# A change to a kernel

A Trainium2 kernel in raw Bass. Each change is traced through the code before it is run; then its result is given, and at the end why.

## The inputs

From the reference program:

~~~python
D_MODEL = 2048
BATCH = 1
SEQ = 256
DEPTH = 2
HEAD_DIM = 128
ATTN_WIDTH = D_MODEL // 2
N_Q_HEADS = ATTN_WIDTH // HEAD_DIM
N_KV_HEADS = max(1, N_Q_HEADS // 4)
GQA_GROUP = N_Q_HEADS // N_KV_HEADS
KV_WIDTH = N_KV_HEADS * HEAD_DIM
WINDOW = 128
BLOCK = 128
GMLP_WIDTH = D_MODEL - ATTN_WIDTH
GMLP_HEAD_DIM = 128
N_GMLP_HEADS = GMLP_WIDTH // GMLP_HEAD_DIM
CHUNK = 128
IN_WIDTH = ATTN_WIDTH + 2 * KV_WIDTH + 2 * GMLP_WIDTH
D_FF = 5632
CONV_WIDTH = 3
ROPE_THETA = 10000.0
EPS = 1e-6
MASK_VALUE = -1e30
DEPTH_2 = 1
ATTN_HEAD_DIM = 64
D_ATTN = D_MODEL // 2
N_ATTN_HEADS = D_ATTN // ATTN_HEAD_DIM
ROT_DIM = ATTN_HEAD_DIM // 4
ROPE_THETA_2 = 500000.0
DILATED_PATTERNS = ((128, 1), (512, 4), (2048, 16))
ATTN_BLOCK = 128
SSM_HEAD_DIM = 64
D_SSM = D_MODEL // 2
N_SSM_HEADS = D_SSM // SSM_HEAD_DIM
SSM_GROUPS = 4
SSM_STATE = 128
CONV_WIDTH_2 = 4
SSD_CHUNK = 128
D_CONV = D_SSM + 2 * SSM_GROUPS * SSM_STATE
DT_MIN = 1e-3
DT_MAX = 1e-1
D_MIX = D_ATTN + D_SSM
def setup_inputs(seed=0):
    out = dict(first_inputs(seed))
    for name, value in second_inputs(seed + 1).items():
        if name != "x":
            out[name + "_2"] = value
    return out
def setup_inputs(seed=0):
    import zlib
    import numpy as np
    out = dict(_drawn_inputs(seed))
    spreads = {}
    factors = {'q_norm_g': 7.435,
     'k_norm_g': 7.569,
     'sink': 8.0,
     'sgu_ln_g': 8.0,
     'sgu_ln_b': 8.0,
     'b_s': 6.525,
     'attn_out_g': 4.281,
     'sgu_out_g': 4.956,
     'norm2_g': 4.859,
     'conv_b': 8.0,
     'g_mix_2': 3.328,
     'g_q_2': 8.0,
     'g_k_2': 8.0,
     'g_attn_out_2': 6.392,
     'conv_b_2': 4.388,
     'd_skip_2': 18.049,
     'g_ssm_out_2': 6.296,
     'g_cross_2': 8.0,
     'g_mem_2': 8.0,
     'g_cq_2': 8.0,
     'g_ck_2': 8.0,
     'g_mlp_2': 12.584}
    for name, (base, spread) in spreads.items():
        noise = np.random.default_rng([zlib.crc32(name.encode()), seed]).standard_normal(out[name].shape)
        drawn = base * np.exp(spread * noise) if base else spread * noise
        out[name] = jnp.asarray(drawn.astype(out[name].dtype))
    for name, factor in factors.items():
        out[name] = (out[name] * factor).astype(out[name].dtype)
    return out
~~~

## The kernel

This version passes the check below. Parts that the changes do not touch are left out, as marked.

~~~python
import math
from contextlib import ExitStack, contextmanager
import numpy as np
import concourse.bass as bass
from concourse import mybir
F32 = mybir.dt.float32
F32R = mybir.dt.float32r
I32 = mybir.dt.int32
ALU = mybir.AluOpType
ACT = mybir.ActivationFunctionType
AX_X = mybir.AxisListType.X
P = 128
T = 256
TB = T // P
D = 2048
KC = D // P
LAYERS = 2
# ... lines 18 to 27 left out
Q2, K2, V2, XBC2, Z2 = 0, 8, 16, 24, 40
# ... lines 29 to 36 left out
LAYER_PIECES = IN1 + KC + BLOCKS1 * (UP1 + DOWN)
P_IN, P_OUT, P_FF = 0, IN1, IN1 + KC
P_IN2 = LAYERS * LAYER_PIECES
P_OUT2 = P_IN2 + IN2
# ... lines 41 to 58 left out
TWO_PI += (2 * math.pi - sum(TWO_PI),)
PI32 = 3.1415925
NORMS = 1
SQUARED, SUMMED = 4, 3
PREPS = 3 * KC
W_IN2 = 0
W_KV = W_IN2 + IN2 - XBC2
W_CQ = W_KV + CROSS_HEADS
W_CV = W_CQ + CROSS_HEADS
W_END = W_CV + CROSS_HEADS
LAYER_SUMS = 8 + 4 * BLOCKS1
S_OUT2 = LAYERS * LAYER_SUMS + 1
S_CO = S_OUT2 + 8
S_FF2 = S_CO + 4
S_END = S_FF2 + 4 * BLOCKS2
UPS2 = LAYERS * (BLOCKS1 - 1)
UPC2 = 2 * LAYERS * BLOCKS1
def build(nc, x, xT, weights, wdt, params1, params2, consts, consts1, conv_rows, ln_rows, gain_rows, mix_rows, w_s, b_s, mem, positions, out):
    ctx = ExitStack()
    with ctx:
        sem = lambda name: ctx.enter_context(nc.semaphore(name))
        place = {"at": nc.sbuf_base + (-nc.sbuf_base) % 32}
        def at(name, shape, dt, offset):
            return nc.alloc_sbuf_tensor_at(name, [P, *shape], dt, offset=offset)
        def fixed(name, shape, dt=F32):
            t = at(name, shape, dt, place["at"])
            place["at"] += -(-4 * int(np.prod(shape)) // 32) * 32
            return t
        w_hi = fixed("w_hi", [W_SLOTS, PIECE], F32R)
        w_lo = fixed("w_lo", [W_SLOTS, PIECE], F32R)
        w_raw = at("w_raw", [W_SLOTS, PIECE], F32, place["at"] - 4 * W_SLOTS * PIECE)
        xs = fixed("x_stream", [TB, D])
        AA = place["at"]
        act_hi = fixed("act_hi", [KC, T], F32R)
        act_lo = fixed("act_lo", [KC, T], F32R)
        HA = place["at"]
        h_hi = fixed("h_hi", [2, 4, T], F32R)
        h_lo = fixed("h_lo", [2, 4, T], F32R)
        AR = place["at"]
        assert place["at"] == AR
        arena = fixed("arena", [IN2, T])
        SQ = place["at"]
        sqa = fixed("square_sums", [2, T])
        sqt = fixed("squares", [2, T])
        bst = fixed("b_s_sb", [P])
        soft = fixed("softmax_small", [2, 6, 8])
        factors = fixed("factors", [2, T])
        nrm, rstd = factors[:, 0], factors[:, 1]
        ms = fixed("mean_square", [T])
        root = fixed("root", [T])
        tmp = fixed("newton", [T])
        cst = fixed("consts_sb", [NK])
        cs2 = fixed("cos_sin_2", [2, T])
        prm2 = fixed("params2_sb", [NP2 + 1])
        tk = fixed("token_factors", [4, 8])
        sst = fixed("x_square_sums", [TB, 4])
        mix_row = fixed("mix_row_sb", [NR])
        pos_sb = fixed("pos_sb", [TB], I32)
# ... lines 117 to 122 stand in the diff
        wst = at("w_s_sb", [8, P], F32, AR + 37 * KB)
        prm1 = at("params1_sb", [LAYERS * NP1 + KC], F32, AR + 41 * KB)
        assert 4 * (LAYERS * NP1 + KC) <= KB
        gr = at("gate_tokens", [TB, 512], F32, AA)
        ur = at("up_tokens", [TB, 512], F32, AA + 4 * KB)
        prev = [at(n, [TB, 512], F32, AA + (8 + 4 * i) * KB) for i, n in enumerate(("gate_prev", "up_prev"))]
        next_ = [at(n, [TB, 512], F32, AA + (16 + 4 * i) * KB) for i, n in enumerate(("gate_next", "up_next"))]
        ga = at("gate_conv", [4, T], F32, AA + 8 * KB)
        ua = at("up_conv", [4, T], F32, AA + 12 * KB)
        hm = at("hidden", [4, T], F32, AA + 16 * KB)
        gs = at("gate_silu", [4, T], F32, SQ)
        uf = at("up_features", [4, T], F32, AA)
        x_fm = at("x_features", [KC, T], F32, HA)
        sq_x = at("sq_x", [KC, T], F32, AR + 16 * KB)
        wdt_sb = at("wdt_sb", [KC * SSM_HEADS], F32, HA + 4 * KB)
        wdt_hi = at("wdt_hi", [KC * SSM_HEADS + 112], F32R, HA + 5 * KB)
        wdt_lo = at("wdt_lo", [KC * SSM_HEADS + 112], F32R, HA + 6 * KB + 512)
        x_sq = cs2[:].rearrange("p a t -> p (a t)")
        r_x, r_a, r_s, r_xx = tk[:, 3, 0:2], tk[:, 3, 2:4], tk[:, 3, 4:6], tk[:, 3, 6:8]
        SK = place["at"]
        fixed("side", [10, T])
        rows = [at(n, [4, 512], F32, o) for n, o in (("gate_rows", AA + 24 * KB), ("up_rows", SK))]
        pt1 = at("pt1", [TB, 4, T], F32, SK)
        kvt = at("key_value_tokens", [TB, 512], F32, AR + 42 * KB)
        qt = [at(f"query_tokens{g}", [TB, 512], F32, AR + (G1 + 4 * g) * KB) for g in range(2)]
        qr = [at(f"roped_queries{g}", [TB, 512], F32, AR + (U1 + 4 * g) * KB) for g in range(2)]
        head_sq = at("head_squares", [20, P], F32, HA)
        tables = [at("query_tables", [2, TB, P], F32, AR + 46 * KB)]
        gain_sb = at("gain_rows_sb", [4, P], F32, AR + V1 * KB)
        gv = at("gate_values", [TB, 1024], F32, AR + G1 * KB)
# ... lines 153 to 155 left out
        gsm = fixed("gate_sums", [4, TB])
# ... lines 157 to 160 left out
        qf2 = fixed("query_factors", [4, HEADS2 * TB])
# ... lines 162 to 166 left out
        dtf = fixed("dt_biased", [T])
        arow = fixed("a_rows", [T])
        dtt = fixed("dt_tokens", [2, TB, SSM_HEADS])
        nat = fixed("neg_a_tokens", [TB, SSM_HEADS])
        a_terms = fixed("a_terms", [T], F32R)
        picks = fixed("row_picks", [SSM_HEADS], F32R)
        dta = at("dt_a_columns", [TB, 3, 32], F32, HA + 12 * KB)
        qk_tok = [at(f"qk_tokens{g}", [TB, 512], F32, AR + (XBC2 + 4 * g) * KB) for g in range(4)]
# ... lines 175 to 187 left out
        cbm = at("cbm", [SSM_GROUPS, 3 * P], F32, AR + (XBC2 + 8) * KB)
# ... lines 189 to 196 left out
        ps = ctx.enter_context(nc.psum_tensor("ps", [P, 8, 512], F32))
# ... lines 198 to 219 left out
        acc_done = sem("acc_done")
        acc_free = sem("acc_free")
# ... lines 222 to 299 left out
        def _(sp):
# ... lines 301 to 311 left out
            with sp.Fori(1, PIECES // W_SLOTS) as i:
                for s in range(W_SLOTS):
                    piece = weights[sp.snap(W_SLOTS * i + s)]
                    sp.wait_ge(acc_done, W_SLOTS * i + (s + 1 - W_SLOTS))
# ... lines 316 to 323 left out
        def _(pool):
# ... lines 325 to 333 left out
            def add_squares(squared, summed, i, src, norm=None):
                if i == 0:
                    if norm is not None:
# ... lines 337 to 342 left out
                G.tensor_tensor(sqa[:], sqa[:], sqt[:], ALU.add).then_inc(x_summed, 1)
                pool.wait_ge(x_summed, summed + i)
            pool.wait_ge(acc_done, 4)
            pool.dma_start(xs[:], x.rearrange("(b p) d -> p b d", p=P)).then_inc(x_tokens_in, 16)
            for l in range(LAYERS):
                P0, N0, SQ0, SU0 = l * LAYER_PIECES, l * NORMS + 1, l * SQUARED, l * SUMMED + 1
                pool.wait_ge(acc_done, P0)
# ... lines 350 to 352 left out
                pool.wait_ge(acc_done, P0 + 4)
# ... lines 354 to 359 left out
                for i in range(4):
                    pool.wait_ge(heads_copied, 2 * l + i // 2 + 1)
                    add_squares(SQ0, SU0, i, proj[:, Q1 + 2 * i:Q1 + 2 * i + 2])
# ... lines 363 to 374 left out
                pool.wait_ge(acc_done, l * LAYER_PIECES + P_FF)
# ... lines 376 to 387 left out
                        pool.wait_ge(conv_done, U0 + 2 * b + 1)
                        rows_of(b + 1, 0)
            N0, SQ0, SU0 = LAYERS * NORMS + 1, LAYERS * SQUARED, LAYERS * SUMMED + 1
            pool.wait_ge(added, S_OUT2 - 4)
            pool.dma_start(wdt_sb[:], wdt.rearrange("p c h -> p (c h)")).then_inc(wdt_in, 16)
            for n in range(4):
                pool.wait_ge(heads_copied, LAYERS * 2 + n + 1)
                add_squares(SQ0, SU0, n, proj[:, Q2 + 2 * n:Q2 + 2 * n + 2], N0 - 1)
            pool.wait_ge(act_ready, KC + LAYERS * PREPS + KC)
            mem_parts = mem.rearrange("(c p) t -> p c t", p=P)
            for j in range(4):
                if j:
                    pool.wait_ge(mem_in, 16 * j)
                pool.dma_start(mem_sb[:, 4 * j:4 * j + 4], mem_parts[:, 4 * j:4 * j + 4]).then_inc(mem_in, 16)
            pool.wait_ge(mem_in, 64)
            for i in range(8):
                add_squares(SQ0 + 4, SU0 + 3, i, mem_sb[:, 2 * i:2 * i + 2], N0 + 1)
        @block.tensor
        def _(pe):
            mm = nc.tensor.matmul
            A_IN, B_IN = (act_hi, act_lo), (actb_hi, actb_lo)
            def wide(p, w, s, acts, ready=None, chunks=range(KC)):
                pe.wait_ge(w_ready, p + 1)
                pe.wait_ge(acc_free, w + 1)
                o = ps[:, s, 0:T]
                for c in chunks:
                    hi, lo = w_hi[:, s, c * P:(c + 1) * P], w_lo[:, s, c * P:(c + 1) * P]
                    if ready is not None:
                        pe.wait_ge(act_ready, ready + c + 1)
                    mm(o, hi, acts[0][:, c], start=c == 0, stop=False)
                    mm(o, hi, acts[1][:, c], start=False, stop=False)
# ... lines 419 to 426 stand in the diff
                    last = mm(ps[:, bank, T:2 * T], w_lo[:, s, c * P:(c + 1) * P], pairs[:, c, 0],
                              start=False, stop=c == KC - 1)
                last.then_inc(acc_done, 1)
            def factor_row(n):
                pe.wait_ge(diag_ready, n + 1)
                mm(ps[:, 7, 0:T], ones, tmp[:], start=True, stop=True).then_inc(row_ready, 1)
            def tokens(p, s, acts, c0, bank, first=True, last=True):
                pe.wait_ge(w_ready, p + 1)
                for b in range(TB):
                    o = ps[:, bank + b, :]
                    for c in range(4):
                        a_hi, a_lo = (a[:, c0 + c, b * P:(b + 1) * P] for a in acts)
                        hi, lo = w_hi[:, s, c * 512:(c + 1) * 512], w_lo[:, s, c * 512:(c + 1) * 512]
                        mm(o, a_hi, hi, start=first and c == 0, stop=False)
                        mm(o, a_lo, hi, start=False, stop=False)
                        end = mm(o, a_hi, lo, start=False, stop=last and c == 3)
                end.then_inc(acc_done, 1)
            def rising_clock():
                pe.wait_ge(zeros_ready, 1)
                for _ in range(7):
                    last = mm(ps[:, 7, 0:T], tmp[:, 0:P], tmp[:], start=True, stop=True)
                last.then_inc(clock_up, 1)
                pe.wait_ge(clock_up, 1)
            def by_pass(p, bank, chunks, ready):
                for term in range(3):
                    for c in chunks:
                        if term == 0:
                            if c == chunks[0]:
                                pe.wait_ge(*ready[0])
                            pe.wait_ge(act_hi_done, 4 * p + c + 1)
# ... lines 457 to 460 left out
                        a = (act_hi, act_hi, act_lo)[term]
# ... lines 462 to 466 left out
            def first_tokens(p, bank):
# ... lines 468 to 472 left out
                last.then_inc(acc_done, 1)
# ... lines 474 to 506 left out
            def mixed(p, group, acts, ready=None):
                for q in range(2):
                    if ready is not None:
                        pe.wait_ge(act_ready, ready + 4 * q + 4)
                    tokens(p + q, (p + q) % W_SLOTS, acts, 4 * q, 2 * (group % 2), q == 0, q == 1)
# ... lines 512 to 533 left out
            for l in range(LAYERS):
# ... lines 535 to 550 left out
                def head_scores(n):
# ... lines 552 to 555 left out
                    scores(l * 2 + n, 4, [(proj[:, Q1 + h], proj[:, K1 + n]) for h in range(4 * n, 4 * n + 4)])
# ... lines 557 to 604 left out
                for m in range(IN1):
# ... lines 606 to 622 left out
                    else:
                        tokens(P0 + m, q, A_IN, 4 * q, bank, q == 0, q == 3)
# ... lines 625 to 638 left out
                for j in range(4):
# ... lines 640 to 643 left out
                    tokens(p, p % W_SLOTS, A_IN, 0, 2 * (j % 2), True, False)
# ... lines 645 to 650 left out
                    tokens(p + 1, (p + 1) % W_SLOTS, A_IN, 4, 2 * (j % 2), False, True)
# ... lines 652 to 658 left out
                def step(b, par, first=False, last=False):
                    p = F0 + UP1 + (b - 1) * (UP1 + DOWN)
                    for half in range(2):
                        if first:
                            pe.wait_ge(up_copied, U0 + half + 1)
                        pe.wait_ge(added, D1 + 4 * (b - 2) + 3 + half)
                        for q in range(4):
                            tokens(p + 4 * half + q, q, B_IN, 4 * q, 2 * half, q == 0, q == 3)
                            if half == 1 and q == 0 and last:
                                half_turned(0)
                            elif half == 1 and q == 1:
                                hidden_turned(b - 1)
                    pe.wait_ge(h_split, H0 + b)
                    for j in range(DOWN):
                        if j < 2:
                            pe.wait_ge(up_copied, U0 + 2 * b + j + 1)
                        pe.wait_ge(added, D1 + 4 * (b - 1) + j - 1)
                        tokens(p + UP1 + j, j, (h_hi[:, 1 - par], h_lo[:, 1 - par]), 0, 2 * (j % 2))
                        if last and j == 0:
                            half_turned(1)
# ... lines 679 to 699 left out
            def dt_products():
                pe.wait_ge(wdt_ready, 1)
                for c in range(KC):
                    hi, lo = (w[:, c * SSM_HEADS:c * SSM_HEADS + P] for w in (wdt_hi, wdt_lo))
                    mm(ps[:, 6, 0:T], hi, act_hi[:, c], start=c == 0, stop=False)
                    mm(ps[:, 6, 0:T], hi, act_lo[:, c], start=False, stop=False)
                    last = mm(ps[:, 6, 0:T], lo, act_hi[:, c], start=False, stop=c == KC - 1)
# ... lines 707 to 736 left out
            def head_scores2(n):
                pe.wait_ge(qk_features, LAYERS * 3 + 2 * (n // 2) + 2)
                for i in reversed(range(4)):
# ... lines 740 to 745 left out
                    for b in range(TB):
                        last = mm(ps[:, 4 + i, keys_of(b, True)], proj[half, Q2 + h // 2, b * P:(b + 1) * P],
                                  proj[half, K2 + h // 2, 0:(b + 1) * P], start=True, stop=True)
# ... lines 749 to 766 left out
            def group_products():
                pe.wait_ge(cv_silu, 16)
                pe.wait_ge(ms_ready, N0 + 1)
                for g in range(SSM_GROUPS):
                    bT, cT = proj[:, XBC2 + 8 + g], proj[:, XBC2 + 12 + g]
# ... lines 772 to 774 left out
            def inputs_transposed():
                pe.wait_ge(cv_silu, 8)
                pe.wait_ge(heads_copied, B0 + 4)
                for kb in range(TB):
                    for c in range(8):
                        o = kb * 8 * P + c * P
                        last = nc.tensor.transpose(ps[:, 4 + o // 512, o % 512:o % 512 + P],
                                                   proj[:, XBC2 + c, kb * P:(kb + 1) * P], ident)
# ... lines 783 to 843 left out
                    heads2(2)
                elif m == 33:
                    probs_transposed2(3)
                elif m == 34:
                    heads2(3)
                elif m == 37:
                    inputs_transposed()
                elif m == 39:
                    pe.wait_ge(xdt_ready, 1)
                    token_sums(7, SU0 + 3)
                elif m == 41:
                    group_products()
                elif m == 42:
                    spread_a(0)
                elif m == 43:
                    spread_a(1)
                elif m == 44:
                    state_heads(0)
                    spread_a(2)
                elif m == 45:
                    state_heads(1)
                    spread_a(3)
                elif m == 46:
                    state_heads(2)
                elif m == 47:
                    state_heads(3)
            for m in range(IN2):
                g, q = m // 4, m % 4
                if m >= XBC2:
                    if m == XBC2:
# ... lines 874 to 880 stand in the diff
                            pe.wait_ge(added, S_OUT2 - 1)
                        pe.wait_ge(act_ready, A0 + 4 * q + 4)
                    elif q == 0:
                        if g == 1:
                            pe.wait_ge(added, S_OUT2)
                        else:
                            pe.wait_ge(mix_copied, g - 1)
                    tokens(P_IN2 + m, q, A_IN, 4 * q, 2 * (g % 2), q == 0, q == 3)
                if m == 0:
                    x_quarter(3, S_OUT2, A0 + 8)
                steps(m)
            for j in range(4):
                if j < 2:
                    pe.wait_ge(acc_free, W_KV + 2 + 2 * j)
                else:
                    pe.wait_ge(added, S_OUT2 + j - 1)
                mixed(P_OUT2 + 2 * j, j, M_IN, A0 + KC if j == 0 else None)
                if j == 0:
                    per_head(S0 + 2, ps[0:16, 4, 0:T], sq_y, 8, per_row=2)
                elif j == 1:
                    pe.wait_ge(rows_ready, 1)
                    pe.wait_ge(skipped, 4)
                    spread(dtf, 6, range(4))
            for j in range(4):
                pe.wait_ge(added, S_OUT2 + 3 + j)
                mixed(P_OUT2 + 8 + 2 * j, j, A_IN, A0 + KC + 8 if j == 0 else None)
            pe.wait_ge(added, S_CO - 1)
            wide(P_KV, W_KV, 0, B_IN, ready=A0 + 2 * KC)
            total_pairs(7, SU0 + 10)
            wide(P_KV + 1, W_KV + 1, 1, B_IN)
# ... lines 911 to 914 left out
            wide(P_KV + 2, W_KV + 2, 2, B_IN)
            x_quarter(2, S_CO, A0 + 3 * KC + 4)
            wide(P_KV + 3, W_KV + 3, 3, B_IN)
            x_quarter(3, S_CO, A0 + 3 * KC + 8)
            wide(P_CQ, W_CQ, 0, A_IN, ready=A0 + 3 * KC)
            factor_row(1)
            per_head(S0 + 3, ps[0:16, 6, 0:T], sq3[:, 4:8], 4)
            wide(P_CQ + 1, W_CQ + 1, 1, A_IN)
            wide(P_CQ + 2, W_CQ + 2, 2, A_IN)
            pe.wait_ge(rows_ready, 2)
            spread(dtf, 4, range(4))
            wide(P_CQ + 3, W_CQ + 3, 3, A_IN)
            wide(P_CV, W_CV, 0, B_IN)
# ... lines 928 to 942 left out
            wide(P_CV + 1, W_CV + 1, 1, B_IN)
            wide(P_CV + 2, W_CV + 2, 2, B_IN)
            def value_turned(c, bank, col):
                pe.wait_ge(acc_free, 4 + W_CV + c + 1)
# ... lines 947 to 958 left out
            wide(P_CV + 3, W_CV + 3, 3, B_IN, chunks=range(8))
# ... lines 960 to 962 left out
            wide(P_CV + 3, W_CV + 3, 3, B_IN, chunks=range(8, KC))
# ... lines 964 to 971 left out
            for j in range(4):
                if j >= 2:
                    pe.wait_ge(added, S_CO + j - 1)
                if j == 0:
                    pe.wait_ge(w_ready, P_CO + 1)
                    pe.wait_ge(acc_free, 4 + W_END)
                    for c in range(4):
                        pe.wait_ge(co_ready, max(c, 1))
                        for b in range(TB):
                            a_hi, a_lo = (a[:, c, b * P:(b + 1) * P] for a in A_IN)
# ... lines 982 to 985 left out
                    last.then_inc(acc_done, 1)
                else:
                    tokens(P_CO + j, j, A_IN, 0, 2 * (j % 2))
# ... lines 989 to 994 left out
            def step2(b, par, first=False):
                p = P_FF2 + UP2 + (b - 1) * (UP2 + DOWN)
                for q in range(4):
# ... lines 998 to 1001 left out
                    features(p + q, q, 4 + q, actsb)
# ... lines 1003 to 1023 left out
        def _(act):
# ... lines 1025 to 1031 left out
            def root_of(k, rows=slice(0, P), dst=root, src=ms):
# ... lines 1033 to 1081 left out
            for j in range(4):
                act.wait_ge(x_in[j], 16)
                prep(act_hi, x_fm, range(4 * j, 4 * j + 4), first_gain)
# ... lines 1085 to 1098 left out
            for l in range(LAYERS):
# ... lines 1100 to 1103 left out
                def tokens_copied(g):
                    act.wait_ge(acc_done, P0 + 4 * g + 4)
# ... lines 1106 to 1121 left out
                def features_copied(g):
                    act.wait_ge(qk_turned, 3 * l + g + 1)
                    dst, bank, n = ((K1, 6, 2), (Q1, 6, 4), (Q1 + 4, 4, 4))[g]
                    A(proj[:, dst:dst + n], psb(bank, n), ACT.Identity).then_inc(qk_features, 1)
                def gelu(g):
                    act.wait_ge(acc_done, P0 + G1 + 4 * g + 4)
# ... lines 1128 to 1147 left out
                def sgu_hi():
                    act.wait_ge(acc_done, P0 + IN1)
                    act.wait_ge(sgu_turned, l + 1)
                    for c in range(8):
                        src = ps[:, 4 + c // 2, c % 2 * T:(c % 2 + 1) * T]
                        rounded(act_hi[:, c], src, g1(C_SG + c)).then_inc(act_hi_done, 1)
# ... lines 1154 to 1156 left out
                def attention_hi(cs):
                    act.wait_ge(heads_copied, l * 2 + 2)
                    for c in cs:
                        rounded(mix_hi[:, c], proj[:, Q1 + c], g1(C_AG + c)).then_inc(act_hi_done, 1)
# ... lines 1161 to 1163 left out
                heads = lambda n: copy_heads(l * 2 + n, 4, proj[:, Q1 + 4 * n:Q1 + 4 * n + 4], 4)
# ... lines 1165 to 1235 left out
                def copy(b, half, p):
                    act.wait_ge(acc_done, p)
# ... lines 1238 to 1307 left out
                for j in range(2, 5):
                    tick(P2 - 4 + j, j % 4)
                    x_hi(X0 + 4, j - 2, act_hi, next_gain)
                    x_squared(2 * l + 1, j - 1, D2 + j)
                tick(P2 + 1, 1)
                x_hi(X0 + 4, 3, act_hi, next_gain)
# ... lines 1314 to 1321 left out
            def group_copied(g):
                act.wait_ge(acc_done, P_IN2 + 4 * g + 4)
# ... lines 1324 to 1337 left out
            def features_copied2(g):
                act.wait_ge(qk_turned, LAYERS * 3 + g + 1)
                dst = (K2, Q2)[g % 2] + 4 * (g // 2)
                A(proj[:, dst:dst + 4], psb(6 - 2 * (g % 2), 4), ACT.Identity,
                  scale=e((E_KG, E_QG)[g % 2])).then_inc(qk_features, 1)
            def conv_last_tap(c):
                act.wait_ge(acc_free, W_IN2 + c + 5)
                if c >= 2:
                    act.wait_ge(cv_silu, c - 1)
                A(cv[:, c % 2], proj[:, XBC2 + c], ACT.Identity, scale=e(E_CONV + 5 * c + 3),
                  bias=e(E_CONV + 5 * c + 4)).then_inc(cv_base, 1)
            def conv_silu(c):
                act.wait_ge(cv_done, c + 1)
                A(proj[:, XBC2 + c], cv[:, c % 2], ACT.Silu).then_inc(cv_silu, 1)
            def silu_z(c):
                act.wait_ge(acc_free, W_IN2 + Z2 - XBC2 + c + 5)
                A(proj[:, Z2 + c], proj[:, Z2 + c], ACT.Silu).then_inc(z_silu, 1)
# ... lines 1355 to 1357 left out
            def attention_hi2(cs):
                act.wait_ge(heads_copied, B0 + 4)
                act.wait_ge(probsT_ready, B0 + 4)
                for c in cs:
                    rounded(mix_hi[:, c], proj[:, Q2 + c], e(E_AG + c)).then_inc(act_hi_done, 1)
# ... lines 1363 to 1368 left out
            heads2 = lambda n: copy_heads(B0 + n, 4, proj[:, Q2 + 2 * n:Q2 + 2 * n + 2], 2)
# ... lines 1370 to 1439 left out
            for m in range(2, IN2):
                tick(P_IN2 + m, m % 4)
                if XBC2 + 1 < m <= XBC2 + 17:
                    conv_silu(m - XBC2 - 2)
                if XBC2 < m <= XBC2 + 16:
                    conv_last_tap(m - XBC2 - 1)
# ... lines 1446 to 1450 left out
            y2 = proj[:, XBC2:XBC2 + 8]
# ... lines 1452 to 1456 left out
            act.wait_ge(acc_done, P_IN2 + IN2)
# ... lines 1458 to 1460 left out
            for c in range(8):
                if c % 2 == 0:
                    act.wait_ge(mixed_ready, c // 2 + 1)
                rounded(act_hi[:, c], y2[:, c], e(E_SG + c)).then_inc(act_hi_done, 1)
# ... lines 1465 to 1480 left out
            x_hi(16, 0, act_hi, cross_gain)
            x_hi(16, 1, act_hi, cross_gain)
            x_root_of(4)
            tick(P_KV + 3, 3)
            x_hi(16, 2, act_hi, cross_gain)
            tick(P_CQ, 0)
            x_hi(16, 3, act_hi, cross_gain)
            act.wait_ge(acc_free, 4 + W_CQ)
# ... lines 1489 to 1494 left out
            act.wait_ge(acc_free, 4 + W_CV)
# ... lines 1496 to 1503 left out
            for i, hs in enumerate((slice(0, 2), slice(2, 3), slice(3, 4))):
                act.wait_ge(heads_ready, B0 + 5 + i)
                A(act_hi[:, hs], ps[:, 4:8, 0:T][:, hs], ACT.Identity).then_inc(co_hi_done, 1)
# ... lines 1507 to 1518 left out
            def first_relu():
                act.wait_ge(acc_done, P_FF2 + 4)
# ... lines 1521 to 1527 left out
            def low_copied(b, p):
                act.wait_ge(acc_done, p)
# ... lines 1530 to 1555 left out
        def _(dve):
            V = nc.vector
            tt, stt, ts = V.tensor_tensor, V.scalar_tensor_tensor, V.tensor_scalar
# ... lines 1559 to 1563 left out
            def inverse_root(k, o, y, dim, rows=slice(0, P), bufs=(ms, root, tmp)):
                ms, root, tmp = bufs
                dve.wait_ge(sums_ready, k + 1)
                ts(ms[rows], o, 1.0 / dim, EPS, ALU.mult, ALU.add).then_inc(ms_ready, 1)
                dve.wait_ge(root_ready, k + 1)
                step(V.reciprocal(y[rows], root[rows]))
                step(stt(tmp[rows], y[rows], -0.5, y[rows], ALU.mult, ALU.mult))
                step(tt(tmp[rows], tmp[rows], ms[rows], ALU.mult))
                return stt(y[rows], tmp[rows], 1.5, y[rows], ALU.add, ALU.mult)
# ... lines 1573 to 1576 left out
            A_IN, B_IN = (act_hi, act_lo), (actb_hi, actb_lo)
            def x_lo(k0, j, dst, gains):
                for c in range(4):
                    if c % 2 == 0:
                        dve.wait_ge(act_hi_done, k0 + 4 * j + c + 2)
                    src = ps[:, 4 + 2 * (j % 2) + c // 2, c % 2 * T:(c % 2 + 1) * T]
                    m = 4 * j + c
                    stt(dst[1][:, m], src, gains(m), hi_of(dst[0][:, m]), ALU.mult, ALU.subtract).then_inc(act_ready, 1)
            def x_mean(n):
                dve.wait_ge(x_squares, 8 * n + 8)
                step(V.tensor_reduce(tk[:, 2, 0:2], sst[:], AX_X, ALU.add))
                ts(tk[:, 0, 0:2], tk[:, 2, 0:2], 1.0 / D, EPS, ALU.mult, ALU.add).then_inc(x_ms, 1)
            def x_inverse(n):
                dve.wait_ge(x_root, n + 1)
                step(V.reciprocal(r_x, tk[:, 1, 0:2]))
                step(stt(tk[:, 2, 0:2], r_x, -0.5, r_x, ALU.mult, ALU.mult))
                step(tt(tk[:, 2, 0:2], tk[:, 2, 0:2], tk[:, 0, 0:2], ALU.mult))
                stt(r_x, tk[:, 2, 0:2], 1.5, r_x, ALU.add, ALU.mult).then_inc(x_factors, 1)
            def x_diagonal(n):
                dve.wait_ge(x_factors, n + 2)
                for b in range(TB):
                    last = ts(tmp[:, b * P:(b + 1) * P], ident, r_x[:, b:b + 1], None, ALU.mult)
                last.then_inc(diag_ready, 1)
            def x_row(k, dst):
                dve.wait_ge(row_ready, k + 1)
                V.tensor_copy(dst, ps[:, 7, 0:T]).then_inc(row_copied, 1)
                dve.wait_ge(row_copied, k + 1)
            def token_root(k, y):
                cols = {0: slice(2, 4), 1: slice(4, 6)}[y]
                bufs = tuple(tk[:, i, cols] for i in range(3))
                step(inverse_root(k, ps[:, 7, 0:2], tk[:, 3, cols], 1024, bufs=bufs))
# ... lines 1608 to 1613 stand in the diff
                    dst = xs[:, b, 512 * j:512 * j + 512]
                    last = stt(dst, ps[:, 2 * (j % 2) + b, :], r[:, b:b + 1], dst, ALU.mult, ALU.add)
                last.then_inc(added, 1)
            def add_plain(p, j):
                dve.wait_ge(acc_done, p + 1)
                dst, bank = xs[:, :, 512 * j:512 * j + 512], 2 * (j % 2)
                tt(dst, dst, ps[:, bank:bank + 2, :], ALU.add).then_inc(added, 1)
            def softmax_max(n, bank, s, buf, factors, mask=None, sink=None, causal=False):
                dve.wait_ge(scores_ready, n + 1)
                src = ps[:, bank:bank + 4, :]
                for i in range(4):
                    for b in range(TB):
                        cols = keys_of(b, causal)
                        if mask is None:
                            last = ts(s[:, i, cols], src[:, i, cols], factors(i, b), None, ALU.mult)
                        else:
                            last = stt(s[:, i, cols], src[:, i, cols], factors(i, b), mask[:, cols], ALU.mult, ALU.add)
                step(last)
                if causal:
                    by_head = buf[:, 4].rearrange("p (h b) -> p h b", b=TB)
                    V.tensor_reduce(by_head[:, :, 0], s[:, :, keys_of(0, True)], AX_X, ALU.max)
                    step(V.tensor_reduce(by_head[:, :, 1], s[:, :, keys_of(1, True)], AX_X, ALU.max))
                else:
                    step(V.tensor_reduce(buf[:, 4], s.rearrange("p h (b k) -> p (h b) k", k=T), AX_X, ALU.max))
                if sink is not None:
                    two = sink[:, :, None].to_broadcast([P, 4, TB])
                    m = buf[:, 4].rearrange("p (h b) -> p h b", b=TB)
                    step(tt(m, m, two, ALU.max))
                    tt(buf[:, 2].rearrange("p (h b) -> p h b", b=TB), two, m, ALU.subtract)
                ts(buf[:, 0], buf[:, 4], -1.0, None, ALU.mult).then_inc(negmax_ready, 1)
            def softmax_norm(n, buf, sink=False):
                dve.wait_ge(exps_ready, n + 1)
                if sink:
                    step(tt(buf[:, 1], buf[:, 1], buf[:, 3], ALU.add))
                V.reciprocal(buf[:, 5], buf[:, 1]).then_inc(shares_ready, 1)
            def tick(p, s):
                split(p + AHEAD, (s + AHEAD) % W_SLOTS)
            V.memset(tmp[:], 0.0).then_inc(zeros_ready, 1)
            for bank in range(4):
                V.memset(soft[:, 0, bank, 0:1], 0.0).then_inc(acc_free, 1)
            V.memset(soft[:, 1, 0, 0:1], 0.0).then_inc(added, 1)
# ... lines 1655 to 1659 left out
            for j in range(4):
                dve.wait_ge(x_in[j], 16)
                prep(4 * j, A_IN, lambda c: x_fm[:, c], range(4 * j, 4 * j + 4), first_gain)
# ... lines 1663 to 1672 left out
            for j in range(1, 4):
                dve.wait_ge(first_squares, j + 1)
                step(tt(sq_x[:, 0:4], sq_x[:, 0:4], sq_x[:, 4 * j:4 * j + 4], ALU.add))
            tt(sqa[:], sq_x[:, 0:2], sq_x[:, 2:4], ALU.add).then_inc(x_summed, 1)
            for l in range(LAYERS):
# ... lines 1678 to 1690 left out
                def roped_heads(g):
                    dve.wait_ge(acc_done, P0 + 4 * g + 4)
# ... lines 1693 to 1701 left out
                    last = tt(dst, dst, turn[:], ALU.add)
# ... lines 1703 to 1706 left out
                def head_means(g):
                    cols = (slice(16, 20), slice(0, 8), slice(8, 16))[g]
                    dve.wait_ge(qkv_copied, 3 * l + g + 1)
                    ts(qf2[:, 0, cols], qf2[:, 2, cols], 1.0 / P, EPS, ALU.mult, ALU.add).then_inc(head_ms, 1)
                def head_factors(g):
                    cols = (slice(16, 20), slice(0, 8), slice(8, 16))[g]
                    ms, root, tmp, y = (qf2[:, i, cols] for i in range(4))
                    dve.wait_ge(head_root, 3 * l + g + 1)
                    step(V.reciprocal(y, root))
                    step(stt(tmp, y, -0.5, y, ALU.mult, ALU.mult))
                    step(tt(tmp, tmp, ms, ALU.mult))
                    step(stt(y, tmp, 1.5, y, ALU.add, ALU.mult))
# ... lines 1719 to 1727 left out
                def centre():
                    dve.wait_ge(gate_copied, 4 * l + 2)
                    step(tt(gsm[:, 2], gsm[:, 0], gsm[:, 1], ALU.add))
                    ts(gsm[:, 2], gsm[:, 2], -1.0 / 1024, None, ALU.mult).then_inc(gate_mean, 1)
                def newton(c0, y):
                    cols = slice(c0, c0 + 2)
                    step(V.reciprocal(y, tk[:, 1, cols]))
                    step(stt(tk[:, 2, cols], y, -0.5, y, ALU.mult, ALU.mult))
                    step(tt(tk[:, 2, cols], tk[:, 2, cols], tk[:, 0, cols], ALU.mult))
                    step(stt(y, tk[:, 2, cols], 1.5, y, ALU.add, ALU.mult))
                def gate_variance():
                    dve.wait_ge(ln_squares, l + 1)
                    ts(tk[:, 0, 6:8], tk[:, 2, 6:8], 1.0 / 1024, EPS, ALU.mult, ALU.add).then_inc(ln_ms, 1)
                def normed_gate():
# ... lines 1742 to 1744 left out
                    for b in range(TB):
                        last = ts(gv[:, b], gv[:, b], gsm[:, 2, b:b + 1], tk[:, 3, 6 + b:7 + b], ALU.add, ALU.mult)
# ... lines 1747 to 1750 left out
                def gate_bias():
                    tt(gv[:], gv[:], over(ln_bias, TB), ALU.add).then_inc(vn_ready, 1)
                def attention_factor():
                    token_root(N0, 0)
                def sgu_mean():
                    dve.wait_ge(sgu_squares, l + 1)
                    ts(tk[:, 0, 4:6], gsm[:, 3], 1.0 / 1024, EPS, ALU.mult, ALU.add).then_inc(sgu_ms, 1)
                def sgu_lo():
                    for c in range(8):
# ... lines 1760 to 1762 left out
                        stt(act_lo[:, c], src, g1(C_SG + c), hi_of(act_hi[:, c]), ALU.mult, ALU.subtract).then_inc(act_ready, 1)
# ... lines 1764 to 1766 left out
                def attention_lo(cs):
                    for c in cs:
                        dve.wait_ge(act_hi_done, A0 + KC + c + 1)
                        stt(mix_lo[:, c], proj[:, Q1 + c], g1(C_AG + c), hi_of(mix_hi[:, c]), ALU.mult,
                            ALU.subtract).then_inc(act_ready, 1)
                def gated_heads(h0):
                    dve.wait_ge(gate_ready, l + 1)
                    dve.wait_ge(gate_copied, 4 * l + 3 + h0 // 4)
                    for h in range(h0, h0 + 4):
                        u = gu[:, :, h * P:(h + 1) * P]
                        f = ps[:, 4 + h // 2, h % 2 * T:(h % 2 + 1) * T].rearrange("p (b d) -> p b d", d=P)
                        last = stt(u, f, bst[:, h:h + 1], u, ALU.add, ALU.mult)
                    last.then_inc(gated, 1)
                def copy_first_probs():
                    dve.wait_ge(probsT_ready, 2 * l + 1)
                    V.tensor_copy(pt1[:].rearrange("p a b t -> p (a b) t"), psb(4, 8)).then_inc(probsT_copied, 1)
# ... lines 1783 to 1859 left out
                def tap_sums(half, terms):
                    dst = (gr, ur)[half]
                    for t in terms:
                        term = (prev[half][:], next_[half][:], row(half, 3))[t]
                        last = tt(dst[:], dst[:], term, ALU.add)
# ... lines 1865 to 1875 left out
                def last_taps(half):
                    dst, bank = (ga, ua)[half], 4 + 2 * half
                    for t in range(2):
                        for c in range(4):
# ... lines 1880 to 1883 left out
                            last = stt(out, src, col(c, half, 2 * t), out, ALU.mult, ALU.add)
# ... lines 1885 to 1938 left out
                for j in range(4):
                    add_plain(P2 - 4 + j, j)
                    tick(P2 - 4 + j, j)
                    if j >= 2:
                        x_lo(A0 + 3 * KC, j - 2, A_IN, next_gain)
                tick(P2, 0)
                x_lo(A0 + 3 * KC, 2, A_IN, next_gain)
                tick(P2 + 1, 1)
                x_mean(2 * l + 1)
                x_lo(A0 + 3 * KC, 3, A_IN, next_gain)
# ... lines 1949 to 1958 left out
            def rotation_angles():
                dve.wait_ge(positions_in, 32)
                token = lambda ap: ap.rearrange("p (b d) -> p b d", b=TB)
                step(V.tensor_copy(sst[:, :, 0], pos_sb[:]))
# ... lines 1963 to 1965 left out
                step(ts(ang[:, 3], ang[:, 2], 1.0 / (2 * math.pi), big, ALU.mult, ALU.add))
                step(ts(ang[:, 3], ang[:, 3], -big, None, ALU.add))
                for part in TWO_PI:
                    step(stt(ang[:, 2], ang[:, 3], -part, ang[:, 2], ALU.mult, ALU.add))
                step(ts(ang[:, 2], ang[:, 2], PI32, -PI32, ALU.min, ALU.max))
                V.tensor_copy(ang[:, 1], ang[:, 2]).then_inc(angles_ready, 1)
                step(ts(ang[:, 3], ang[:, 2], math.pi / 2, 2 * math.pi, ALU.is_gt, ALU.mult))
                step(ts(ang[:, 2], ang[:, 2], math.pi / 2, None, ALU.add))
# ... lines 1974 to 1986 left out
            def qk_sums(g):
                f = (kf2, qf2)[g % 2]
                dve.wait_ge(mix_copied, g + 1)
                step(V.tensor_reduce(by_block(f[:, 2], g), qk_sq[g % 2][:].rearrange("p b (h d) -> p b h d", d=64), AX_X, ALU.add))
                ts(by_block(f[:, 0], g), by_block(f[:, 2], g), 1.0 / 64, EPS, ALU.mult, ALU.add).then_inc(head_ms, 1)
            def qk_factors(g):
                ms, root, tmp, y = (by_block((kf2, qf2)[g % 2][:, i], g) for i in range(4))
                dve.wait_ge(head_root, LAYERS * 3 + g + 1)
                step(V.reciprocal(y, root))
                step(stt(tmp, y, -0.5, y, ALU.mult, ALU.mult))
                step(tt(tmp, tmp, ms, ALU.mult))
                step(stt(y, tmp, 1.5, y, ALU.add, ALU.mult))
                if g % 2:
                    step(ts(y, y, 64 ** -0.5, None, ALU.mult))
            def qk_rotated(g):
# ... lines 2002 to 2007 left out
                last = tt(heads[:, :, :, 0:16], rot_a[:], rot_b[:], ALU.add)
# ... lines 2009 to 2016 left out
            def biased_steps():
                dve.wait_ge(dt_sums, 1)
                step(tt(dtf[r16], ps[r16, 6, 0:T], rstd[r16], ALU.mult))
                step(ts(dtf[r16], dtf[r16], prm2[r16, E_DTB:E_DTB + 1], None, ALU.add))
                stt(dtr[r16, 1], dtf[r16], -1.0, dtf[r16], ALU.mult, ALU.min).then_inc(softplus_in, 1)
            def softplus():
                dve.wait_ge(softplus_out, 1)
                step(stt(dtr[r16, 2], dtf[r16], 0.0, dtr[r16, 1], ALU.max, ALU.add))
                ts(dtr[r16, 3], dtr[r16, 2], prm2[r16, NP2:NP2 + 1], -1.0, ALU.mult, ALU.mult).then_inc(dt_rows, 1)
            def steps_copied():
                dve.wait_ge(dtT_ready, 1)
                V.memset(dta[:], 0.0)
                for k in range(3):
                    rows = slice(32 * k, 32 * k + 32)
                    V.tensor_copy(picks[rows], ident[rows, 32 * k:32 * k + 16])
                step(V.tensor_copy(dtt[:].rearrange("p a b t -> p (a b t)"), ps[:, 4, 0:4 * SSM_HEADS]))
                V.tensor_copy(dta[:, :, :, 0:16], dtt[:, 1][:, :, None, :].to_broadcast([P, TB, 3, 16])).then_inc(dtt_copied, 1)
            def running_copied():
                dve.wait_ge(a_ready, 1)
                V.tensor_copy(arow[0:96], ps[0:96, 5, 0:T]).then_inc(a_copied, 1)
            def running_split():
                dve.wait_ge(a_copied, 1)
                step(V.tensor_copy(a_terms[0:96], arow[0:96]))
                step(tt(dtf[0:96], arow[0:96], hi_of(a_terms[0:96]), ALU.subtract))
                for rows in (slice(32, 64), slice(64, 96)):
                    last = V.tensor_copy(a_terms[rows], dtf[rows])
# ... lines 2043 to 2045 left out
                V.tensor_copy(a_terms[rows], dtf[rows]).then_inc(terms_ready, 1)
# ... lines 2047 to 2049 left out
            def conv_taps(c):
                x = proj[:, XBC2 + c]
                dve.wait_ge(cv_base, c + 1)
                for k in (1, 2):
                    step(stt(cv[:, c % 2, k:T], x[:, 0:T - k], e(E_CONV + 5 * c + 3 - k), cv[:, c % 2, k:T],
                             ALU.mult, ALU.add))
                stt(cv[:, c % 2, 3:T], x[:, 0:T - 3], e(E_CONV + 5 * c), cv[:, c % 2, 3:T],
                    ALU.mult, ALU.add).then_inc(cv_done, 1)
# ... lines 2058 to 2064 left out
            def attention_lo2(cs):
                for c in cs:
                    dve.wait_ge(act_hi_done, A0 + KC + c + 1)
                    stt(mix_lo[:, c], proj[:, Q2 + c], e(E_AG + c), hi_of(mix_hi[:, c]), ALU.mult,
# ... lines 2069 to 2078 left out
            def exponents(g):
# ... lines 2080 to 2083 left out
                for i in range(4):
                    h = 4 * g + i
                    src = ps[:, 4 + i // 2, i % 2 * T:(i % 2 + 1) * T]
                    ts(dec[:, g % 2, i, 0:T], src, nat[:, 0, h:h + 1], 0.0, ALU.add, ALU.min)
                    last = ts(dec[:, g % 2, i, T:T + P], src[:, P:T], nat[:, 1, h:h + 1], 0.0, ALU.add, ALU.min)
# ... lines 2089 to 2093 left out
            y = proj[:, XBC2:XBC2 + 8]
            def skip(g):
                dve.wait_ge(y_ready, g + 1)
                for i in range(2):
                    c = 2 * g + i
                    last = stt(y[:, c], y[:, c], e(E_SKIP + c), ps[:, 6 + g % 2, i * T:(i + 1) * T], ALU.mult, ALU.add)
                last.then_inc(skipped, 1)
            def times_z(cols, groups):
                dve.wait_ge(skipped, groups)
                dve.wait_ge(z_silu, cols.stop)
                tt(y[:, cols], y[:, cols], proj[:, Z2:Z2 + 8][:, cols], ALU.mult).then_inc(y_done, 1)
            def steps(m):
                if m == 4:
                    x_row(0, rstd)
# ... lines 2108 to 2143 left out
                elif m == 19:
                    probs2(1)
                    qk_factors(3)
                elif m == 24:
                    maxima2(2)
                elif m == 26:
                    maxima2(3)
                elif m == 27:
                    probs2(2)
                elif m == 29:
                    probs2(3)
                elif m == 37:
                    scaled_inputs()
                elif m == 39:
                    attention_lo2(range(4))
                    attention_factor2()
                elif m == 41:
                    masked_products()
                    attention_lo2(range(4, 8))
                elif m == 42:
                    exponents(0)
                elif m == 43:
                    exponents(1)
                elif m == 44:
                    exponents(2)
                    skip(0)
                elif m == 45:
                    exponents(3)
                    skip(1)
                elif m == 46:
# ... lines 2174 to 2180 stand in the diff
                if XBC2 < m <= XBC2 + 16:
                    conv_taps(m - XBC2 - 1)
                steps(m)
            times_z(slice(0, 6), 3)
            skip(3)
            times_z(slice(6, 8), 4)
            tick(P_OUT2, 0)
            add_scaled(P_OUT2 + 1, 0, r_a)
            tick(P_OUT2 + 1, 1)
            inverse_root(N0 + 1, ps[0:16, 4, 0:T], dtf, 256, r16).then_inc(rows_ready, 1)
            tick(P_OUT2 + 2, 2)
            add_scaled(P_OUT2 + 3, 1, r_a)
            tick(P_OUT2 + 3, 3)
            dve.wait_ge(y_done, 2)
            dve.wait_ge(spread_ready, 1)
            for g in range(SSM_GROUPS):
                y2 = y[:, 2 * g:2 * g + 2]
                tt(y2, y2, over(psb(6, 4)[:, g], 2), ALU.mult).then_inc(mixed_ready, 1)
            tick(P_OUT2 + 4, 0)
            for g in range(SSM_GROUPS):
                dve.wait_ge(mixed_ready, g + 1)
                prep(A0 + KC + 8 + 2 * g, A_IN, lambda c: y[:, c], range(2 * g, 2 * g + 2), lambda c: e(E_SG + c))
            for m in range(5, KC):
                if m % 2 and m < 8:
                    add_scaled(P_OUT2 + m, m // 2, r_a)
                elif m % 2:
                    add_plain(P_OUT2 + m, m // 2 - 4)
                tick(P_OUT2 + m, m % 4)
                if m >= 8:
                    prep(A0 + 2 * KC + 2 * m - 16, B_IN, lambda c: mem_sb[:, c], range(2 * m - 16, 2 * m - 14),
                         lambda c: e(E_MEM + c))
# ... lines 2212 to 2214 left out
            step(inverse_root(N0 + 2, ps[:, 7, 0:T], rstd, D))
            evac_scaled(P_KV, 0, pr3[:, 4])
            evac_scaled(P_KV + 1, 1, pr3[:, 5])
            x_mean(4)
            tick(P_KV + 2, 2)
            x_lo(A0 + 3 * KC, 0, A_IN, cross_gain)
            x_lo(A0 + 3 * KC, 1, A_IN, cross_gain)
            x_inverse(4)
            x_diagonal(4)
            evac_scaled(P_KV + 2, 2, pr3[:, 6])
            tick(P_KV + 3, 3)
            x_lo(A0 + 3 * KC, 2, A_IN, cross_gain)
            evac_scaled(P_KV + 3, 3, pr3[:, 7])
# ... lines 2228 to 2230 left out
            x_lo(A0 + 3 * KC, 3, A_IN, cross_gain)
            tick(P_CQ + 1, 1)
            x_row(1, nrm)
            evac_scaled(P_CQ, 0, pr3[:, 0], nrm)
            inverse_root(N0 + 3, ps[0:16, 6, 0:T], dtf, P, r16).then_inc(rows_ready, 1)
            evac_scaled(P_CQ + 1, 1, pr3[:, 1], nrm)
            evac_scaled(P_CQ + 2, 2, pr3[:, 2], nrm)
# ... lines 2238 to 2241 left out
            evac_scaled(P_CQ + 3, 3, pr3[:, 3], nrm)
            tick(P_CQ + 3, 3)
            evac_scaled(P_CV, 0, pr3[:, 8])
# ... lines 2245 to 2248 left out
            evac_scaled(P_CV + 1, 1, pr3[:, 9])
            tick(P_CV + 1, 1)
            softmax_norm(B0 + 4, soft[:, 0])
            evac_scaled(P_CV + 2, 2, pr3[:, 10])
            def values_of(k, heads, bank, cols):
                dve.wait_ge(vT_ready, 1 + k)
                V.tensor_copy(vt3[:, :, heads].rearrange("p a (h d) -> p a h d", d=P),
# ... lines 2256 to 2259 left out
            evac_scaled(P_CV + 3, 3, pr3[:, 11])
            values_of(2, slice(3 * P, 4 * P), 2, slice(0, T))
            for i, hs in enumerate((slice(0, 2), slice(2, 3), slice(3, 4))):
                dve.wait_ge(co_hi_done, i + 1)
                tt(act_lo[:, hs], ps[:, 4:8, 0:T][:, hs], hi_of(act_hi[:, hs]), ALU.subtract).then_inc(co_ready, 1)
# ... lines 2265 to 2281 left out
            def halves_summed(b):
                dve.wait_ge(up_copied, UPC2 + b + 1)
                tt(uf[:], ps[:, 4:8, 0:T], uf[:], ALU.add).then_inc(up_summed, 1)
# ... lines 2285 to 2367 left out
    at = 0
# ... lines 2369 to 2434 left out
~~~

## The check

Each version is built for the chip and then run in the instruction-level simulator with its race detector on. The run must end, and the outputs must be finite and agree with the reference within bounds. A version can fail by a data race, a semaphore race, a deadlock, NaN or inf, wrong values, a read of memory that it has not written, or a refusal by the build. The simulator fills memory that was never written with NaN and refuses most reads of bytes that still belong to an earlier tile.

## Change 1, to the kernel above

~~~diff
--- before.py
+++ after.py
@@ -117,6 +117,7 @@
         assert place["at"] <= nc.sbuf_usable_end, (place["at"], nc.sbuf_usable_end)
         KB = 1024
         proj = arena
+        acts_in = at("acts_in", [2, KC, T], F32R, AA).rearrange("p a c t -> p c a t")
         actsb = at("actsb", [KC, 2, T], F32R, AR)
         actb_hi, actb_lo = actsb[:, :, 0], actsb[:, :, 1]
         cst1 = at("consts1_sb", [NJ], F32, AR + 32 * KB)
@@ -419,8 +420,10 @@
                     last = mm(o, lo, acts[0][:, c], start=False, stop=c == KC - 1)
                 if chunks[-1] == KC - 1:
                     last.then_inc(acc_done, 1)
-            def features(p, s, bank, pairs):
+            def features(p, s, bank, pairs, free=None):
                 pe.wait_ge(w_ready, p + 1)
+                if free is not None:
+                    pe.wait_ge(acc_free, free)
                 for c in range(KC):
                     mm(ps[:, bank, :], w_hi[:, s, c * P:(c + 1) * P], pairs[:, c], start=c == 0, stop=False)
                 for c in range(KC):
@@ -874,7 +877,7 @@
                         pe.wait_ge(mix_copied, 5)
                     elif m == XBC2 + 2:
                         pe.wait_ge(mix_copied, 6)
-                    wide(P_IN2 + m, W_IN2 + m - XBC2, q, A_IN)
+                    features(P_IN2 + m, q, q, acts_in, W_IN2 + m - XBC2 + 1)
                 else:
                     if g == 0:
                         if q == 0:
@@ -1608,6 +1611,10 @@
             def evac_scaled(p, s, dst, factors=rstd):
                 dve.wait_ge(acc_done, p + 1)
                 tt(dst, ps[:, s, 0:T], factors, ALU.mult).then_inc(acc_free, 1)
+            def halves_scaled(p, s, dst):
+                dve.wait_ge(acc_done, p + 1)
+                step(V.tensor_reduce(tmp[:], ps[:, s, :].rearrange("p (a t) -> p t a", a=2), AX_X, ALU.add))
+                tt(dst, tmp[:], rstd, ALU.mult).then_inc(acc_free, 1)
             def add_scaled(p, j, r):
                 dve.wait_ge(acc_done, p + 1)
                 for b in range(TB):
@@ -2174,7 +2181,7 @@
                     skip(2)
             for m in range(AHEAD, IN2):
                 if m >= XBC2:
-                    evac_scaled(P_IN2 + m, m % 4, proj[:, m])
+                    halves_scaled(P_IN2 + m, m % 4, proj[:, m])
                 if 43 <= m <= 46:
                     masked(m - 43)
                 tick(P_IN2 + m, m % 4)
~~~

### Trace

1. The hunks, in order.
 - Hunk 1: a new SBUF view `acts_in` at `AA`, shape [2, KC, T] in F32R, permuted to [P, KC, 2, T]. It overlays `act_hi` and `act_lo`.
 - Hunk 2: `features` gains `free=None`, an optional wait on `acc_free`.
 - Hunk 3: in the PE loop, for m >= XBC2, `wide(...)` becomes `features(..., acts_in, W_IN2 + m - XBC2 + 1)`. It writes PSUM bank q (0 to 3), now all 512 columns instead of 0:T.
 - Hunk 4: a new DVE helper `halves_scaled` reduces both halves of a bank into `tmp`, then multiplies by `rstd`.
 - Hunk 5: the DVE loop uses `halves_scaled` for m >= XBC2, writing `proj[:, m]`.

2. Geometry of `acts_in`. `act_hi = fixed("act_hi", [KC, T], F32R)` takes 16 * 256 * 4 = 16384 bytes, a multiple of 32. It starts at AA, so `act_lo` starts at AA + 16384. In [2, KC, T], index a=1 begins 16 * 256 elements on, which is 16384 bytes. So `acts_in[:, c, 0]` is exactly `act_hi[:, c]` and `acts_in[:, c, 1]` is `act_lo[:, c]`. No new space is taken. The view ends at HA, inside allocated memory.

3. Is the moving operand legal? `pairs[:, c]` is [P, 2, T] with a step of 4096 elements between the halves and unit step inside. Partitions come from dim 0, and 4096 fits the 16-bit step that the Trainium skill describes on its SBUF page. The 512 moving columns and 512 fp32 outputs are one PSUM bank, the matmul limit. `actsb` passes the same [2, T] shape to the same `ps[:, bank, :]` in `step2`; only the half step differs (256 there). The dtype of both operands is F32R as before. Closed.

4. The arithmetic. The first pass writes `ps[:, bank, :]` with `w_hi` times (hi | lo): columns 0:T hold w_hi*a_hi, T:2T hold w_hi*a_lo. `start=c == 0` covers the whole 512 columns, so both halves are freshly started. The tail adds `w_lo` times `pairs[:, c, 0]` into T:2T with `start=False`, so T:2T becomes w_hi*a_lo + w_lo*a_hi. The old `wide` summed those same three products in one region. Adding the halves gives the same value up to rounding order. `last.then_inc(acc_done, 1)` comes once per piece, as in `wide`, so `acc_done` counts do not move.

5. Do the waits carry over? `wide(P_IN2 + m, W_IN2 + m - XBC2, ...)` waited for `w_ready` p + 1 and `acc_free` w + 1.
 - The new call waits for `w_ready` p + 1 and `acc_free` W_IN2 + m - XBC2 + 1, the same numbers.
 - `acc_free` starts at 4 from the four memsets. m=24 asks for 1; m=28 asks for 5, met when m=24 is evacuated; m=36 asks for 13, met by the ninth evacuation (m=32, bank 0); m=47 asks for 24, met by the twentieth (m=43, bank 3).
 - `halves_scaled` increments `acc_free` once, on its second instruction, so the series is unchanged.
 - ACT's `act.wait_ge(acc_free, W_IN2 + c + 5)` for c=0 is 5, met when `proj[:, 24]` has been written. The increment sits on the `tt` that writes it. Closed.

6. The newly used columns T:2T of banks 0 to 3: is anything still reading them at m=24? The token groups before used full banks, group 4 in banks 0 and 1, group 5 in banks 2 and 3. `mix_copied` 5 (the wait before the elif for XBC2 + 2) covers group 4, and `mix_copied` 6 at m=26 covers group 5; both copies cover both blocks b, whole banks. The printed step helpers of this phase use banks 4 to 7 (`inputs_transposed`, `exponents`, `skip`, `token_sums(7, ...)`). Some helpers' bodies are left out, among them the matmuls of `group_products`; `exponents` and `skip`, which read what two of them write, print banks 4 and up.

7. The exit of the phase. `mixed(P_OUT2 ...)` for j=0 waits for `acc_free` W_KV + 2 = 26, that is 22 evacuations, m=24 to 45, so banks 0 and 1 (m=44, 45) are drained. j=1 waits for 28, all 24, so banks 2 and 3 are free. Since the increment follows the reduce, both halves have been read. Closed.

8. `halves_scaled` itself. `step(V.tensor_reduce(tmp[:], ps[:, s, :].rearrange("p (a t) -> p t a", a=2), AX_X, ALU.add))` reads [P, T, 2] and writes [P, T]. VectorE may read PSUM, there is one PSUM input, and the output is fp32 in SBUF. The `step` wrapper surrounds dependent DVE pairs all through the kernel, as in `inverse_root`; here it separates the write of `tmp` from the `tt` that reads it. That matters because the Trainium skill's VectorE page says program order alone does not make a same-engine read-after-write safe. `tt(dst, tmp[:], rstd, ...)` has two SBUF inputs starting at partition 0, one quadrant.

9. Does `tmp` clash with another user? Printed users are `inverse_root` with default bufs, `x_diagonal`, the initial memset, `rising_clock` and `factor_row` on PE.
 - `rising_clock` reads zeros, once by its single `clock_up` count, at the start.
 - `factor_row(0)` must be finished before `x_row(0, rstd)` at m == 4 passes `row_ready`; DVE reaches m=24 only later.
 - `attention_factor2` at m=39 is unseen; `attention_factor`, its first-half counterpart, calls `token_root`, which uses `tk` bufs.
 - `inverse_root(N0 + 1, ...)` follows the loop on the same queue. It writes `tmp` only after a wait on `root_ready` and earlier stepped instructions.
 - `x_diagonal(4)` and `factor_row(1)` come much later.
 The layout lines left out could put another view on `tmp`; the printed lines show none.

10. Write-after-read on `tmp`: can the reduce at m+1 overwrite it while the `tt` of m still reads? The DVE is strict FIFO, and the VectorE page has the next op start only after the pipe empties. Besides, from m=25 to 40, `conv_taps` puts `step` waits between the two. Only read-then-write needs covering here, and in-order reading covers it.

11. `rstd` lives from `x_row(0, rstd)` through m=47 as before, since the replaced `evac_scaled` read it too. `inverse_root(N0 + 2, ..., rstd, D)` overwrites it only after the loop.

12. Overwrites of the activations. The second pass re-reads `act_hi` after all first-pass products. ACT writes `act_hi` again only after `act.wait_ge(acc_done, P_IN2 + IN2)`, and m=47's increment is on its last matmul. DVE's later `prep` into `act_lo` waits for `mixed_ready`, behind DVE's own m=47 evacuation. PE's `act_ready` waits for all 16 chunks happen in the earlier token groups (q = 0 to 3 at g == 0), so both halves are written before m=24.

13. Weighing. Counts, banks, aliases and arithmetic all close on printed lines. The riskiest new access is the write of `tmp`, closed by `x_row(0, rstd)` at m == 4 standing behind `row_ready`; the remaining doubt is an unseen user or overlay of `tmp`. The forecast is a pass.

Verdict before the run: it passes the check (chance of passing: 77 in 100).

### Result

The version read memory that it had not written, or went out of bounds.

~~~text
RuntimeError: Attempt to read data for sbuf tensor acts_in_73 (id: 30) accessed memory that's potentially conflicting with
  - act_hi_53 (line 82, 
~~~

## Trying a fix

The message, cut after `line 82, `, says a read through `acts_in_73` (id: 30) touches memory that still belongs to `act_hi_53`, whose line is 82. Hunk 1 set this off: `acts_in = at("acts_in", ...)` allocates a second tensor at `AA`. The addresses agree, as step 2 computes, but every write of the activations in the printed code names `act_hi` or `act_lo`, and none names `acts_in`. The first `features(..., acts_in, ...)` at m == XBC2 therefore reads bytes owned by another tensor. A repair must let writers and the wide reader share one tensor, with unchanged addresses. `actsb` already does this: `actb_hi` and `actb_lo` are its slices. Allocating the pair once mends both halves and all 24 calls; the `act_lo` half lies in the same read.

~~~diff
--- before.py
+++ after.py
@@ -90,6 +90,6 @@
         xs = fixed("x_stream", [TB, D])
         AA = place["at"]
-        act_hi = fixed("act_hi", [KC, T], F32R)
-        act_lo = fixed("act_lo", [KC, T], F32R)
+        acts = fixed("acts", [2, KC, T], F32R)
+        act_hi, act_lo = acts[:, 0], acts[:, 1]
         HA = place["at"]
         h_hi = fixed("h_hi", [2, 4, T], F32R)
@@ -118,5 +118,5 @@
         KB = 1024
         proj = arena
-        acts_in = at("acts_in", [2, KC, T], F32R, AA).rearrange("p a c t -> p c a t")
+        acts_in = acts[:].rearrange("p a c t -> p c a t")
         actsb = at("actsb", [KC, 2, T], F32R, AR)
         actb_hi, actb_lo = actsb[:, :, 0], actsb[:, :, 1]
~~~

All three names now index one tensor, so the read finds bytes written under its own tensor. The allocation stays 32768 bytes, `HA` does not move, and no semaphore count changes. Slices in place of tensors already serve as `actb_hi` and `actb_lo` in the same helpers. The remaining risks are a left-out line that needs `act_hi` as a tensor rather than a slice, and a later fault, likely around `tmp`, that the refusal hid. A pass is favoured. Chance of passing: 82 in 100.

The patched version failed with a data race.

~~~text
RaceCondition: Single-core race (core 0)
WRITE(newton_64) without proper synchronization with prior op READ(newton_64) which is DVE instruction #1399, but this WRITE is only synchronized with DVE instructions through #1398.
Prior Instruction I-14955 : DVE TensorTensor wait:S[dve_step]>=340 out=[dt.float32@arena_56_set+10496:[[12288, 128], [1, 256]]] in=[dt.float32@newton_64_set:[[256, 128], [1, 256]], dt.float32@factors_61_set+256:[[512, 128], [1, 256]]] op=AluOpType.mult  update:S[acc_free]++1
Current Instruction I-14969 : DVE TensorReduce wait:S[acc_done]>=395 out=[dt.float32@newton_64_set:[[256, 128], [1, 256]]] in=[dt.float32@ps_set+1024:[[4096, 128], [1, 256], [256, 2]]] op=AluOpType.add axis=AxisListType.X  update:S[dve_step]++1
~~~

### A second try, on top of the first

The first fault is gone: products now read the shared activation tensor, and a race that it hid shows. The earlier read is the `tt` of `halves_scaled`, DVE instruction #1399 (I-14955), waiting `dve_step` 340; its output at `arena_56_set+10496` is `proj[:, 41]`, since 10496 = 41 * 256. The later write is the `tensor_reduce` at m=42, I-14969, from `ps_set+1024`, bank 2, into the same `tmp` (`newton_64`). It is ordered only through #1398. `conv_taps` puts steps after the `tt` only for m=25 to 40, so nothing covers 41 to 42, and step 10 wrongly trusted queue order. A repair must order the reuse or remove it. Reducing into `dst` removes it: each m has its own `proj[:, m]`, and no count is needed.

~~~diff
--- before.py
+++ after.py
@@ -1614,6 +1614,6 @@
             def halves_scaled(p, s, dst):
                 dve.wait_ge(acc_done, p + 1)
-                step(V.tensor_reduce(tmp[:], ps[:, s, :].rearrange("p (a t) -> p t a", a=2), AX_X, ALU.add))
-                tt(dst, tmp[:], rstd, ALU.mult).then_inc(acc_free, 1)
+                step(V.tensor_reduce(dst, ps[:, s, :].rearrange("p (a t) -> p t a", a=2), AX_X, ALU.add))
+                tt(dst, dst, rstd, ALU.mult).then_inc(acc_free, 1)
             def add_scaled(p, j, r):
                 dve.wait_ge(acc_done, p + 1)
~~~

The loop no longer reuses a buffer between pieces. The reduce writes `dst` behind the same `acc_done` wait that the old `evac_scaled` had, the step orders the in-place multiply, and readers still wait for its `acc_free` increment. Counts and space do not move. The bank is released only after the reduce has been waited for. What remains is a fault later in the run, such as a left-out helper touching columns T:2T; a pass is likely. Chance of passing: 86 in 100.

The patched version passed the check.

The run confirms both repairs together on the simulator; the last was not run alone, and the patched version was not run on a chip. The second patch cures the race, adds no wait and gives up nothing of the change. No other printed place needs it. Line 82 in the first message is the shared `return nc.alloc_sbuf_tensor_at(...)` in `at`, through which `act_hi` is allocated.

## Why change 1 failed

The deciding rule of the first fault comes from the check's text and the first message: the simulator refuses most reads that do not go through the allocation under which the bytes were last written. Before the change `wide` read `act_hi` and `act_lo`, the same names that the writers used. A chip would read the intended values, since the addresses agree; only the checker objects to this fault (not run on a chip).

The second rule comes from the race message: a write that reuses a buffer must be ordered by a wait or an explicit drain after the earlier read of it, even when both run on the DVE, whose queue order alone does not count here. Before the change `evac_scaled` took a bank to `dst` in one instruction, with no buffer between.

The trace in hindsight. Step 2 proved that `acts_in[:, c, 0]` is exactly `act_hi[:, c]` in address and took that as identity; step 12 then closed with "both halves are written before m=24". Neither asked under which name the bytes were written. The neighbouring `actb_hi, actb_lo = actsb[:, :, 0], actsb[:, :, 1]` shows the safe form. Step 13 counts the aliases as closed and calls the write of `tmp` the riskiest new access. The read of `acts_in` failed first, though `tmp` failed next, and not through the unseen user or overlay that the step feared: both accesses are in `halves_scaled`.

Step 10 was wrong for this check. It accepted that "in-order reading covers it", and the second run refused exactly that. The VectorE page also says that a next op that is not held starts earlier. The step had already named the range of m in which `conv_taps` puts waits between the two; the iterations after that range were where to look. The patched version needs no such wait, because no scratch buffer is shared between iterations.

To carry over. When a change adds a new allocation over the bytes of live tensors to get a combined view, check that all the bytes it reads were last written under the new name; matching addresses and waits alone do not satisfy this checker for most reads, while views of one allocation do. When a change adds a scratch buffer reused by each iteration, look in every iteration for a wait that orders the next write after the last read.
